# A change to a kernel

A Trainium2 kernel in Tile. Each change is traced through the code before it is run; then its result is given, and at the end why.

## The inputs

From the reference program:

~~~python
D_MODEL = 2048
BATCH = 1
SEQ = 256
DEPTH = 2
DEC_BATCH = 8
DEC_SEQ = 1
PAST_LEN = 2048
PAGE_SIZE = 128
N_MIXERS = 2
POOL_WINDOWS = (2, 4, 8, 16)
N_POOL_GROUPS = len(POOL_WINDOWS)
POOL_GROUP = D_MODEL // N_POOL_GROUPS
POOL_CTX = max(POOL_WINDOWS) - 1
GLA_HEADS = 4
GLA_KEY_DIM = D_MODEL // 2
GLA_VAL_DIM = D_MODEL
GLA_DK = GLA_KEY_DIM // GLA_HEADS
GLA_DV = GLA_VAL_DIM // GLA_HEADS
GLA_GATE_RANK = 16
GLA_GATE_TEMP = 16.0
GLA_CHUNK = 16
GLA_IN = 2 * GLA_KEY_DIM + 2 * GLA_VAL_DIM + GLA_GATE_RANK
D_FF = 4 * D_MODEL
LN_EPS = 1e-5
RMS_EPS = 1e-5
DN_ALPHA = (2 * DEPTH) ** 0.25
DN_BETA = (8 * DEPTH) ** -0.25
N_POOL_LAYERS = (DEPTH + 1) // 2
N_GLA_LAYERS = DEPTH // 2
kernel_name = "hybrid_pool_gla_deepnorm_step"
_drawn_inputs = setup_inputs
def setup_inputs(seed: int = 0) -> dict:
    key = jax.random.key(seed)
    ks = jax.random.split(key, 24)
    f32 = jnp.float32
    nrm = lambda k, shape, s: jax.random.normal(k, shape, f32) * s
    return {
        "x_prompt": nrm(ks[0], (BATCH, SEQ, D_MODEL), 1.0),
        "x_sample": nrm(ks[1], (DEC_BATCH, DEC_SEQ, D_MODEL), 1.0),
        "state_pool": nrm(ks[2], (N_POOL_LAYERS, DEC_BATCH, POOL_CTX, D_MODEL), 1.0),
        "state_gla": nrm(ks[3], (N_GLA_LAYERS, DEC_BATCH, GLA_HEADS, GLA_DK, GLA_DV), 0.5),
        "pool_w": nrm(ks[4], (N_POOL_LAYERS, N_POOL_GROUPS, POOL_GROUP, POOL_GROUP), POOL_GROUP ** -0.5 * DN_BETA),
        "pool_scale": 1.0 + nrm(ks[5], (N_POOL_LAYERS, D_MODEL), 0.1),
        "gla_w_in": nrm(ks[6], (N_GLA_LAYERS, D_MODEL, GLA_IN), D_MODEL ** -0.5),
        "gla_w_gate_up": nrm(ks[7], (N_GLA_LAYERS, GLA_GATE_RANK, GLA_KEY_DIM), GLA_GATE_RANK ** -0.5),
        "gla_gate_bias": nrm(ks[8], (N_GLA_LAYERS, GLA_KEY_DIM), 0.1),
        "gla_norm_w": 1.0 + nrm(ks[9], (N_GLA_LAYERS, GLA_DV), 0.1),
        "gla_w_out": nrm(ks[10], (N_GLA_LAYERS, GLA_VAL_DIM, D_MODEL), GLA_VAL_DIM ** -0.5 * DN_BETA),
        "ln_mix_g": 1.0 + nrm(ks[11], (DEPTH, D_MODEL), 0.1),
        "ln_mix_b": nrm(ks[12], (DEPTH, D_MODEL), 0.02),
        "mlp_w1": nrm(ks[13], (DEPTH, D_MODEL, D_FF), D_MODEL ** -0.5),
        "mlp_b1": nrm(ks[14], (DEPTH, D_FF), 0.02),
        "mlp_w2": nrm(ks[15], (DEPTH, D_FF, D_MODEL), D_FF ** -0.5 * DN_BETA),
        "mlp_b2": nrm(ks[16], (DEPTH, D_MODEL), 0.02),
        "ln_ffn_g": 1.0 + nrm(ks[17], (DEPTH, D_MODEL), 0.1),
        "ln_ffn_b": nrm(ks[18], (DEPTH, D_MODEL), 0.02),
    }
def setup_inputs(seed=0):
    import zlib
    import numpy as np
    out = dict(_drawn_inputs(seed))
    spreads = {}
    factors = {'gla_norm_w': 2.707, 'mlp_b1': 3.798}
    for name, (base, spread) in spreads.items():
        noise = np.random.default_rng([zlib.crc32(name.encode()), seed]).standard_normal(out[name].shape)
        drawn = base * np.exp(spread * noise) if base else spread * noise
        out[name] = __import__('jax').numpy.asarray(drawn.astype(out[name].dtype))
    for name, factor in factors.items():
        out[name] = (out[name] * factor).astype(out[name].dtype)
    return out
~~~

## The kernel

This version passes the check below.

~~~python
from contextlib import ExitStack
import concourse.bass as bass
import concourse.tile as tile
from concourse import mybir
F32 = mybir.dt.float32
F32R = mybir.dt.float32r
U8 = mybir.dt.uint8
AF = mybir.ActivationFunctionType
ALU = mybir.AluOpType
PSUM = bass.MemoryType.PSUM
P = 128
D = 2048
KT = D // P
NP = 256
NS = 8
N = NP + NS
NX = N + 2
DFF = 8192
NBLK = DFF // D
HEADS = 4
DK = 256
DV = 512
GATE_RANK = 16
CTX = 15
WINDOWS = (2, 4, 8, 16)
EPS = 1e-5
ALPHA = 4 ** 0.25
LEVELS = (1, 2, 4, 8, 16, 32, 64)
OFF = {}
_at = 0
for _n, _w in (("pool_scale", 16), ("mix_g0", 16), ("mix_b0", 16), ("ffn_g0", 16), ("ffn_b0", 16), ("mix_g1", 16),
               ("mix_b1", 16), ("ffn_g1", 16), ("ffn_b1", 16), ("b1_0", 64), ("b1_1", 64), ("b2_0", 16), ("b2_1", 16),
               ("gate_bias", 8), ("norm_w", 4)):
    OFF[_n] = _at
    _at += _w
NPAR = _at
def hybrid_step(tc, a, o, stop=None):
    nc = tc.nc
    with ExitStack() as ctx, tc.manual_schedule(engines={mybir.EngineType.PE}):
        _body(ctx, tc, nc, a, o, stop)
def _body(ctx, tc, nc, a, o, stop):
    V, S, PE, G = nc.vector, nc.scalar, nc.tensor, nc.gpsimd
    pool = lambda name, bufs, **kw: ctx.enter_context(tc.tile_pool(name=name, bufs=bufs, **kw))
    keep = pool("keep", 1)
    hp = pool("hp", 1)
    rawp = pool("raw", 2)
    wp = pool("wp", 6)
    work = pool("work", 6)
    acc = pool("acc", 4, space=PSUM)
    misc = pool("misc", 1, space=PSUM)
    def wtile():
        return work.tile([P, N], F32, name="wt")
    def bank(tag):
        return misc.tile([P, 512], F32, name=tag, bufs=2 if tag == "ma" else 1)
    par = keep.tile([P, NPAR], F32, name="par")
    ones = keep.tile([P, P], F32, name="ones")
    ident = keep.tile([P, P], F32, name="ident")
    epst = keep.tile([P, 1], F32, name="epst")
    lnr = keep.tile([P, N], F32, name="lnr")
    lnm = keep.tile([P, N], F32, name="lnm")
    lnq = keep.tile([P, N], F32, name="lnq")
    ZT = keep.tile([P, KT, N], F32, name="zt")
    Z = [ZT[:, t] for t in range(KT)]
    def prm(name, i):
        return par[:, OFF[name] + i:OFF[name] + i + 1]
    def hslot(s, i, shape, dt, name):
        return hp.tile(shape, dt, name=name, tag=f"{s}{i}")
    class Parts:
        def __init__(self, s, pairs=range(8)):
            self.s = s
            self.hi, self.lo = [None] * KT, [None] * KT
            self.pairs = {}
            for i in pairs:
                self.fresh(i)
        def fresh(self, i):
            th = hslot(self.s, i, [P, 2, NX], F32R, "hh")
            tl = hslot(self.s, 8 + i, [P, 2, NX], F32R, "hl")
            self.pairs[i] = th, tl
            for e in range(2):
                self.hi[2 * i + e], self.lo[2 * i + e] = th[:, e], tl[:, e]
        def pair(self, m):
            return self.pairs[m // 2]
    units = []
    def mlp_units(l):
        for b in range(NBLK):
            units.extend(a["w1"][l, b * KT + m] for m in range(KT))
            units.extend(a["w2"][l, b, m] for m in range(KT))
    mlp_units(0)
    gla_at = len(units)
    units.extend(a["win"][u] for u in range(48))
    units.extend(a["wout"][u] for u in range(KT))
    mlp_units(1)
    ready = {}
    state = {"next": 0, "use": 0}
    AHEAD = 2
    HALF = D // 2
    def stage():
        u = state["next"]
        state["next"] += 1
        raw = rawp.tile([P, D], F32, name="raw")
        nc.sync.dma_start(raw, units[u])
        parts = []
        for h in range(2):
            src = raw[:, h * HALF:(h + 1) * HALF]
            hi = wp.tile([P, HALF], F32R, name="whi")
            lo = wp.tile([P, HALF], F32R, name="wlo")
            S.copy(hi, src)
            V.tensor_tensor(lo, src, hi.bitcast(F32), op=ALU.subtract)
            parts.append((hi, lo))
        ready[u] = parts
    def next_unit():
        u = state["use"]
        state["use"] += 1
        while state["next"] < min(u + 1 + AHEAD, len(units)):
            stage()
        return ready.pop(u)
    def mm3(ps, whi, wlo, xh, xl, start, stop_):
        PE.matmul(ps, lhsT=whi, rhs=xh, start=start, stop=False)
        PE.matmul(ps, lhsT=whi, rhs=xl, start=False, stop=False)
        PE.matmul(ps, lhsT=wlo, rhs=xh, start=False, stop=stop_)
    background = []
    pending = []
    def slot():
        for e in list(pending):
            e[0] -= 1
            if e[0] <= 0:
                pending.remove(e)
                e[1]()
        for chain in list(background):
            if next(chain, "done") == "done":
                background.remove(chain)
    def later(n, fn):
        pending.append([n, fn])
    def project(x, ncol=N):
        w = next_unit()
        ps = acc.tile([P, NX], F32, name="ps")
        for k in range(KT):
            c = slice((k % 8) * P, (k % 8 + 1) * P)
            hi, lo = w[k // 8]
            mm3(ps[:, :ncol], hi[:, c], lo[:, c], x.hi[k][:, :ncol], x.lo[k][:, :ncol], k == 0, k == KT - 1)
            if k % 4 == 3:
                slot()
        return ps
    def split(x, m, src):
        S.copy(x.hi[m][:, :N], src)
        V.tensor_tensor(x.lo[m][:, :N], src, x.hi[m][:, :N].bitcast(F32), op=ALU.subtract)
    def rsqrt(out, v, y0, t):
        S.activation(y0, v, AF.Abs_reciprocal_sqrt, bias=epst)
        V.scalar_tensor_tensor(t, y0, -0.5, y0, ALU.mult, ALU.mult)
        V.scalar_tensor_tensor(t, v, EPS, t, ALU.add, ALU.mult)
        V.scalar_tensor_tensor(out, t, 1.5, y0, ALU.add, ALU.mult)
    class Norm:
        def __init__(self, name, x, by_pe=False):
            self.g, self.b = name.replace("_", "_g"), name.replace("_", "_b")
            self.x = x
            self.by_pe = by_pe
            self.n = 0
            self.met = 0
            self.done = 0
            self.sd, self.sq, self.c = lnm, lnq, lnr
            if x is not None:
                at = OFF[self.g]
                gb = par[:, at:at + 2 * KT].rearrange("p (c m) -> p m c", c=2)
                for m in range(0, KT, 2):
                    hi, lo = x.pair(m)
                    G.tensor_copy(hi[:, :, N:], gb[:, m:m + 2])
                    G.tensor_tensor(lo[:, :, N:], gb[:, m:m + 2], hi[:, :, N:].bitcast(F32), op=ALU.subtract)
        def add(self, ps, scale=1.0):
            m = self.n
            self.n += 1
            V.scalar_tensor_tensor(Z[m], ps[:, :N], scale, Z[m], ALU.mult, ALU.add)
            if m == 1:
                V.tensor_tensor(self.sd, Z[0], Z[1], op=ALU.add)
            elif 1 < m < 8:
                V.tensor_tensor(self.sd, self.sd, Z[m], op=ALU.add)
            if m == 7:
                later(1, self.centre)
            if m >= 8:
                self.gather(m)
        def centre(self):
            cp = bank("ma")[:, :N]
            PE.matmul(cp, lhsT=ones, rhs=self.sd, start=True, stop=True)
            S.mul(self.c, cp, 1.0 / 1024)
            for t in (8, 9):
                V.tensor_tensor(Z[t], Z[t], self.c, op=ALU.subtract)
            background.append(self.catch_up())
        def catch_up(self):
            for t in range(8):
                V.tensor_tensor(Z[t], Z[t], self.c, op=ALU.subtract)
                self.gather(t)
                if t + 10 < KT:
                    V.tensor_tensor(Z[t + 10], Z[t + 10], self.c, op=ALU.subtract)
                yield
                if not self.by_pe:
                    yield
        def gather(self, t):
            x = self.x
            if x is not None:
                S.mul(x.hi[t][:, :N], Z[t], prm(self.g, t))
                V.scalar_tensor_tensor(x.lo[t][:, :N], Z[t], prm(self.g, t), x.hi[t][:, :N].bitcast(F32), ALU.mult, ALU.subtract)
            self.met += 1
            if self.met == 1:
                S.activation(self.sq, Z[t], AF.Square)
            else:
                sq = wtile()
                S.activation(sq, Z[t], AF.Square)
                if self.met < KT:
                    V.tensor_tensor(self.sq, self.sq, sq, op=ALU.add)
                else:
                    self.last = sq
            if t == 9:
                V.tensor_tensor(self.sd, Z[8], Z[9], op=ALU.add)
            elif 9 < t < KT - 1:
                V.tensor_tensor(self.sd, self.sd, Z[t], op=ALU.add)
        def stats(self):
            assert self.met == KT
            p1, p2 = bank("ma")[:, :N], bank("mb")[:, :N]
            PE.matmul(p1, lhsT=ones, rhs=self.sd, start=True, stop=False)
            PE.matmul(p2, lhsT=ones, rhs=self.sq, start=True, stop=False)
            PE.matmul(p1, lhsT=ones, rhs=Z[KT - 1], start=False, stop=True)
            PE.matmul(p2, lhsT=ones, rhs=self.last, start=False, stop=True)
            t, v, y0 = wtile(), wtile(), wtile()
            S.activation(t, p1, AF.Square, scale=1.0 / D)
            V.scalar_tensor_tensor(v, p2, 1.0 / D, t, ALU.mult, ALU.subtract)
            rsqrt(lnr, v, y0, t)
            V.scalar_tensor_tensor(lnm, p1, 1.0 / D, lnr, ALU.mult, ALU.mult)
        def apply(self, m, out, scale, bias):
            V.tensor_tensor(Z[m], Z[m], lnr, op=ALU.mult)
            V.tensor_tensor(Z[m], Z[m], lnm, op=ALU.subtract)
            S.activation(out, Z[m], AF.Identity, scale=scale, bias=bias)
        def settled(self, m, x, l):
            y = wtile()
            self.apply(m, y, prm(self.g, m), prm(self.b, m))
            S.activation(Z[m], y, AF.Identity, scale=ALPHA, bias=prm(f"b2_{l}", m))
            split(x, m, y)
        def normalise(self, x):
            for m in range(KT):
                y = wtile()
                self.apply(m, y, prm(self.g, m), prm(self.b, m))
                split(x, m, y)
                self.done = m + 1
                yield
                yield
    def settle(ps, rows=P):
        col = work.tile([P, 2], F32, name="col")
        t = wtile()
        V.tensor_scalar(col[:rows], ps[:rows, N:NX], -1.0, None, ALU.mult)
        V.tensor_tensor(t[:rows], ps[:rows, :N], lnr[:rows], op=ALU.mult)
        V.scalar_tensor_tensor(t[:rows], lnm[:rows], col[:rows, 0:1], t[:rows], ALU.mult, ALU.add)
        return t[:rows], col[:rows, 1:2]
    def mlp(l, norm, x, h, nxt):
        later(2, norm.stats)
        for b in range(NBLK):
            for m in range(KT):
                bias = prm(f"b1_{l}", b * KT + m)
                if b == 0:
                    t, col = settle(project(x, NX))
                    V.tensor_tensor(col, bias, col, op=ALU.subtract)
                    S.activation(t, t, AF.Relu, bias=col)
                else:
                    t = wtile()
                    S.activation(t, project(x)[:, :N], AF.Relu, bias=bias)
                S.activation(t, t, AF.Square)
                split(h, m, t)
            if b == NBLK - 1:
                ln = Norm(f"ffn_{l}", nxt() if nxt else None)
            for m in range(KT):
                ps = project(h)
                if b == 0:
                    norm.settled(m, x, l)
                if b < NBLK - 1:
                    V.tensor_tensor(Z[m], Z[m], ps[:, :N], op=ALU.add)
                else:
                    ln.add(ps)
        return ln
    LA = ZT[:, 0:8]
    SCALE = 1.0 / 16.0
    def gla(gctx, norm, xp, x, hg):
        gp = gctx.enter_context(tc.tile_pool(name="gp", bufs=1))
        masks = gp.tile([P, 576], U8, name="masks")
        wup = gp.tile([P, HEADS * DK], F32, name="wup", tag="s0", bufs=3)
        nwh = gp.tile([P, 4], F32, name="nwh")
        mf = gp.tile([P, 576], F32, name="mf", tag="s0", bufs=3)
        nc.gpsimd.dma_start(mf, a["masks"])
        V.tensor_copy(masks, mf)
        nc.sync.dma_start(wup, a["wup"])
        V.tensor_scalar(nwh, par[:, OFF["norm_w"]:OFF["norm_w"] + 4], 0.5, None, ALU.mult)
        rr = [gp.tile([P, N], F32, name=f"rr{i}") for i in range(2)]
        sa = gp.tile([P, 8, NS], F32, name="sa")
        at = gp.tile([P, 3 * P], F32, name="at")
        qpad = gp.tile([P, 2, NS, 32], F32, name="qpad")
        kt_ = [gp.tile([P, 2, NP], F32, name=f"kt{i}") for i in range(2)]
        V.memset(at, 0.0)
        V.memset(qpad, 0.0)
        for t in kt_:
            V.memset(t, 0.0)
        wg = gp.tile([P, KT * 32], F32, name="wg", tag="st", bufs=2)
        low = gp.tile([P, N], F32, name="low", tag="st", bufs=2)
        nc.sync.dma_start(wg, a["wgk"])
        pick = gp.tile([2 * NS, NS], F32R, name="pick")
        G.tensor_tensor(pick, ident[:2 * NS, :NS], ident[:2 * NS, NS:2 * NS], op=ALU.add)
        def gate_low():
            ps = bank("mc")[:, :NX]
            for j in range(4):
                for e, part in enumerate((xp.hi, xp.lo)):
                    for g in range(4):
                        k = 4 * j + g
                        PE.matmul(ps[32 * g:32 * g + 32], lhsT=wg[:, 32 * k:32 * k + 32], rhs=part[k].bitcast(F32),
                                  start=j == 0 and e == 0, stop=j == 3 and e == 1, tile_position=(0, 32 * g))
            t, col = settle(ps)
            V.tensor_scalar(low, t, col, None, ALU.subtract)
        def gate_up():
            tc.keep_in_program_order(S.preload_act_table_set("natural_log_exp_and_others"))
            for t in range(8):
                yield
                while norm.done <= t:
                    yield
                ps = bank("ma")[:, :N]
                PE.matmul(ps, lhsT=wup[:, t * P:(t + 1) * P], rhs=low, start=True, stop=True)
                b = prm("gate_bias", t)
                e = wtile()
                S.activation(e, ps, AF.Abs, bias=b)
                S.activation(e, e, AF.Exp, scale=-1.0)
                S.activation(e, e, AF.Ln, bias=1.0)
                V.tensor_scalar(LA[:, t], ps, b, 0.0, ALU.add, ALU.min)
                V.tensor_tensor(LA[:, t], LA[:, t], e, op=ALU.subtract)
            S.activation(sa, LA[:, :, NP:], AF.Exp, scale=SCALE)
        def pairs(t, s):
            return t.rearrange("p h (g two s) -> p h g two s", two=2, s=s)
        def blocks(s):
            return at.rearrange("p (b c) -> p b c", b=3)
        class Head:
            def __init__(self, h):
                self.h = h
                self.la = LA[:, 2 * h:2 * h + 2]
                self.pre = self.la[:, :, :NP]
                if h:
                    self.k = hslot(hg, 2 * h, [P, 2, N], F32, "k")
                    self.q = hslot(hg, 2 * h + 1, [P, 2, N], F32, "q")
                else:
                    self.k = gp.tile([P, 2, N], F32, name="k0")
                    self.q = gp.tile([P, 2, N], F32, name="q0")
                self.vtok = None
                self.oT = ZT[:, (8, 12, 0, 4)[h]:(8, 12, 0, 4)[h] + 4]
                self.turned = 0
                self.attended = self.sampled = self.normed = False
                self.lag = {}
            def advance(self, s):
                p, f = pairs(self.pre, s), pairs(self.suf, s)
                shape = [P, 2, NP // (2 * s), s]
                ta = p[:, :, :, 0, s - 1:s].broadcast_to(shape)
                tb = p[:, :, :, 1, s - 1:s].broadcast_to(shape)
                V.tensor_tensor(f[:, :, :, 0], f[:, :, :, 0], tb, op=ALU.add)
                V.tensor_tensor(p[:, :, :, 1], p[:, :, :, 1], ta, op=ALU.add)
            def prepare(self, s, li):
                four = lambda t: t.rearrange("p (h g s) -> p h g s", h=2, s=s)
                ex = gp.tile([P, NP], F32, name="ex", bufs=2)
                qt = gp.tile([P, 2, P], F32, name="qt", bufs=2)
                S.activation(four(ex), pairs(self.pre, s)[:, :, :, 1], AF.Exp, scale=SCALE)
                V.tensor_tensor(qt.rearrange("p h (g s) -> p h g s", s=s), pairs(self.q[:, :, :NP], s)[:, :, :, 1],
                                four(ex), op=ALU.mult)
                kt = self.k
                if s > 1:
                    ey = gp.tile([P, NP], F32, name="ey", bufs=2)
                    S.activation(four(ey), pairs(self.suf, s)[:, :, :, 0], AF.Exp, scale=SCALE)
                    kt = kt_[li % 2]
                    V.tensor_tensor(pairs(kt, s)[:, :, :, 0], pairs(self.k[:, :, :NP], s)[:, :, :, 0], four(ey), op=ALU.mult)
                self.lag[li] = kt, qt
                self.advance(s)
            def product(self, s, li):
                kt, qt = self.lag.pop(li)
                sc = bank("ma")
                if s < P:
                    for b in range(2):
                        for hf in range(2):
                            PE.matmul(sc[:, b * 64:b * 64 + 64], lhsT=kt[:, hf, b * P:b * P + P],
                                      rhs=qt[:, hf, b * 64:b * 64 + 64], start=hf == 0, stop=hf == 1)
                    for b in range(2):
                        dst = at[:, 2 * b * P:(2 * b + 1) * P].rearrange("p (g two s) -> p g two s", two=2, s=s)[:, :, 1]
                        V.copy_predicated(dst, masks[:, li * 64:li * 64 + 64].rearrange("p (g s) -> p g s", s=s),
                                          sc[:, b * 64:b * 64 + 64].rearrange("p (g s) -> p g s", s=s))
                else:
                    for hf in range(2):
                        PE.matmul(sc[:, :P], lhsT=kt[:, hf, :P], rhs=qt[:, hf], start=hf == 0, stop=hf == 1)
                    S.copy(at[:, P:2 * P], sc[:, :P])
            def diagonal(self):
                sc = bank("ma")
                for b in range(2):
                    c = slice(b * P, b * P + P)
                    for hf in range(2):
                        PE.matmul(sc[:, c], lhsT=self.k[:, hf, c], rhs=self.q[:, hf, c], start=hf == 0, stop=hf == 1)
                for b in range(2):
                    V.copy_predicated(at[:, 2 * b * P:(2 * b + 1) * P], masks[:, 448:576], sc[:, b * P:b * P + P])
            def value(self, t, ps, raw):
                v = wtile()
                evacuate(v, ps, raw)
                vp = work.tile([P, 2 * NS], F32R, name="vp", bufs=4)
                V.tensor_copy(vp[:, :NS], v[:, NP:])
                V.tensor_tensor(vp[:, NS:], v[:, NP:], vp[:, :NS].bitcast(F32), op=ALU.subtract)
                def turn():
                    if t == 0:
                        self.vtok = [hslot(hg, 8 + 2 * self.h + b, [P, DV], F32, "vtok") for b in range(2)]
                        self.vs = gp.tile([2 * NS, DV], F32R, name="vs", bufs=2)
                    tp = bank("ma")
                    for b in range(2):
                        PE.transpose(tp[:, b * P:b * P + P], v[:, b * P:b * P + P], ident)
                    PE.transpose(tp[:2 * NS, NP:NP + P], vp.bitcast(F32), ident)
                    c = slice(t * P, t * P + P)
                    for b in range(2):
                        V.tensor_copy(self.vtok[b][:, c], tp[:, b * P:b * P + P])
                    S.copy(self.vs[:, c], tp[:2 * NS, NP:NP + P])
                    self.turned = t + 1
                if not raw:
                    later(2, turn)
                else:
                    self.turns = getattr(self, "turns", []) + [turn]
                    if t == 3:
                        for e, fn in enumerate(self.turns):
                            later(2 + e, fn)
            def attend(self, t):
                c = slice(t * P, t * P + P)
                ps = bank("ma")
                PE.matmul(ps[:, :NP], lhsT=self.vtok[0][:, c], rhs=at[:, :NP], start=True, stop=False)
                PE.matmul(ps[:, P:NP], lhsT=self.vtok[1][:, c], rhs=at[:, NP:], start=False, stop=True)
                S.copy(self.oT[:, t, :NP], ps[:, :NP])
            def chain(self):
                lv = list(enumerate(LEVELS + (P,)))
                self.suf = gp.tile([P, 2, NP], F32, name="suf")
                V.memset(self.suf, 0.0)
                self.prepare(1, 0)
                self.prepare(2, 1)
                yield
                yield
                self.diagonal()
                yield
                for li, s in lv:
                    self.product(s, li)
                    if li + 2 < len(lv):
                        self.prepare(lv[li + 2][1], li + 2)
                    yield
                    yield
                kd = kt_[0]
                S.activation(kd, self.suf, AF.Exp, scale=SCALE)
                V.tensor_tensor(kd, self.k[:, :, :NP], kd, op=ALU.mult)
                while self.turned < 4:
                    yield
                for t in range(4):
                    yield
                    self.attend(t)
                self.attended = True
                yield
                ktok = gp.tile([P, 2, 2, P], F32, name="ktok")
                tp = bank("ma")
                for b in range(2):
                    for hf in range(2):
                        c = (2 * b + hf) * P
                        PE.transpose(tp[:, c:c + P], kd[:, hf, b * P:b * P + P], ident)
                V.tensor_copy(ktok.rearrange("p b h c -> p (b h c)"), tp)
                yield
                for hf in range(2):
                    yield
                    ps = bank("ma")
                    for b in range(2):
                        PE.matmul(ps, lhsT=ktok[:, b, hf], rhs=self.vtok[b], start=b == 0, stop=b == 1)
                    st = gp.tile([P, DV], F32, name="st", bufs=2)
                    S.copy(st, ps)
                    nc.gpsimd.dma_start(o["ngp"][self.h, hf], st)
            def rms(self):
                ss = wtile()
                for t in range(4):
                    if t == 0:
                        S.activation(ss, self.oT[:, t], AF.Square)
                    else:
                        sq = wtile()
                        S.activation(sq, self.oT[:, t], AF.Square)
                        V.tensor_tensor(ss, ss, sq, op=ALU.add)
                yield
                yield
                ps = bank("ma")[:, :N]
                PE.matmul(ps, lhsT=ones, rhs=ss, start=True, stop=True)
                v, y0, t = wtile(), wtile(), wtile()
                self.r = rr[self.h % 2]
                V.tensor_scalar(v, ps, 1.0 / DV, None, ALU.mult)
                rsqrt(self.r, v, y0, t)
                for t in range(4):
                    V.scalar_tensor_tensor(self.oT[:, t], self.oT[:, t], nwh[:, t:t + 1], self.r, ALU.mult, ALU.mult)
                self.normed = True
                yield
            def samples(self):
                h = self.h
                s0s = {}
                def load(b):
                    s0s[b] = gp.tile([P, 2, DV], F32, name="s0", bufs=3)
                    nc.sync.dma_start(s0s[b], a["st"][h, b])
                    for hf in range(2):
                        S.mul(s0s[b][:, hf], s0s[b][:, hf], sa[:, 2 * h + hf, b:b + 1])
                load(0)
                load(1)
                while self.turned < 4:
                    yield
                for r in range(2):
                    V.tensor_copy(qpad[:, :, 4 * r:4 * r + 4, r], self.q[:, :, NP + 4 * r:NP + 4 * r + 4])
                yield
                op = bank("mb")
                def contract(b):
                    c, r = b % 4, b // 4
                    for hf in range(2):
                        PE.matmul(op[32 * c:32 * c + 32], lhsT=qpad[:, hf, b], rhs=s0s[b][:, hf],
                                  start=r == 0 and hf == 0, stop=r == 1 and hf == 1, tile_position=(0, 32 * c))
                for b in range(NS):
                    vb = bank("mc")
                    PE.matmul(vb, lhsT=pick[:, b:b + 1].broadcast_to([2 * NS, P]), rhs=self.vs, start=True, stop=True)
                    s0 = s0s[b]
                    for hf in range(2):
                        V.scalar_tensor_tensor(s0[:, hf], vb, self.k[:, hf, NP + b:NP + b + 1], s0[:, hf], ALU.mult, ALU.add)
                    nc.gpsimd.dma_start(o["ngs"][h, b], s0)
                    yield
                    yield
                    contract(b)
                    if b + 2 < NS:
                        load(b + 2)
                    yield
                os_ = gp.tile([P, DV], F32, name="os", tag="st", bufs=2)
                S.copy(os_, op)
                yield
                yield
                tp = bank("ma")
                for t in range(4):
                    PE.transpose(tp[:, t * P:t * P + P], os_[:, t * P:t * P + P], ident)
                tv = tp.rearrange("p (t c r) -> p t r c", t=4, c=4)
                V.tensor_copy(self.oT[:, :, NP:].rearrange("p t (r c) -> p t r c", r=2), tv[:, :, :2])
                self.sampled = True
            def gate(self, t, ps, gated):
                th = wtile()
                S.activation(th, ps[:, :N], AF.Tanh, scale=0.5)
                V.scalar_tensor_tensor(th, th, 1.0, ps[:, :N], ALU.add, ALU.mult)
                V.tensor_tensor(th, th, self.oT[:, t], op=ALU.mult)
                m = 4 * self.h + t
                split(gated, m, th)
        def wait_head(h, flag):
            while len(heads) <= h or not flag(heads[h]):
                yield
        def main_chain():
            yield from gate_up()
            background.append(sample_chain())
            while norm.done < KT:
                yield
            for h in range(HEADS):
                yield from wait_head(h, lambda x: x.ready)
                yield from heads[h].chain()
        def sample_chain():
            for h in range(HEADS):
                yield from wait_head(h, lambda x: x.ready)
                yield from heads[h].samples()
        def rms_chain():
            for h in range(HEADS):
                yield from wait_head(h, lambda x: x.sampled and x.attended)
                yield from heads[h].rms()
        def evacuate(dst, ps, raw, scale=1.0):
            if raw:
                t, col = settle(ps)
                V.tensor_scalar(dst, t, col, scale, ALU.subtract, ALU.mult)
            else:
                S.mul(dst, ps[:, :N], scale)
        heads = []
        gated = Parts(hg, ())
        later(2, norm.stats)
        for h in range(HEADS):
            raw = h == 0
            src, ncol = (xp, NX) if raw else (x, N)
            while h and norm.done < KT:
                slot()
            hd = Head(h)
            hd.ready = False
            heads.append(hd)
            for hf in range(2):
                ps = project(src, ncol)
                if h == 0 and hf == 0:
                    background.append(norm.normalise(x))
                evacuate(hd.k[:, hf], ps, raw)
            if h == 0:
                gate_low()
                background.append(main_chain())
                background.append(rms_chain())
            for hf in range(2):
                evacuate(hd.q[:, hf], project(src, ncol), raw, SCALE)
            hd.ready = True
            for t in range(4):
                hd.value(t, project(src, ncol), raw)
        for h in range(HEADS):
            for t in range(4):
                ps = project(x)
                while not heads[h].normed:
                    slot()
                if t == 0:
                    gated.fresh(2 * h)
                    gated.fresh(2 * h + 1)
                heads[h].gate(t, ps, gated)
        assert not background and not pending
        return gated
    xs = Parts("a")
    with tc.tile_pool(name="poolp", bufs=2) as pp:
        band, xt = {}, {}
        pw, px = {}, {}
        def load(g):
            pw[g] = pp.tile([P, D], F32, name="pw", bufs=3)
            xt[g] = pp.tile([P, 3, 4 * P], F32, name="xt")
            band[g] = pp.tile([P, 280], F32, name="band")
            nc.sync.dma_start(xt[g], a["xt"][g])
            nc.sync.dma_start(band[g], a["band"][g])
            nc.sync.dma_start(pw[g], a["pw"][g])
        def pooled(g):
            x, w = xt.pop(g), band.pop(g)
            for t in range(4):
                c = slice(t * P, t * P + P)
                m = 4 * g + t
                ps = bank("ma")[:, :N]
                PE.matmul(ps[:, :P], lhsT=x[:, 0, c], rhs=w[:, :P], start=True, stop=True)
                PE.matmul(ps[:, P:NP], lhsT=x[:, 1, c], rhs=w[:, 144:272], start=True, stop=False)
                PE.matmul(ps[:, P:P + 16], lhsT=x[:, 0, c], rhs=w[:, P:144], start=False, stop=True)
                PE.matmul(ps[:, NP:], lhsT=x[:, 2, c], rhs=w[:, 272:], start=True, stop=True)
                if t % 2 == 0:
                    px[m // 2] = hslot("b", m // 2, [P, 2, N], F32, "px")
                S.copy(px[m // 2][:, t % 2], ps)
                tp = bank("mb" if t % 2 else "mc")
                for e in range(3):
                    PE.transpose(tp[:, e * P:e * P + P], x[:, e, c], ident)
                S.mul(Z[m][:, :NP], tp[:, :NP], ALPHA)
                S.mul(Z[m][:, NP:], tp[:, 3 * P - NS:3 * P], ALPHA)
        def pool_products(g):
            w = pw.pop(g)
            for mt in range(4):
                ps = acc.tile([P, NX], F32, name="ps")
                for k in range(4):
                    c = slice((k * 4 + mt) * P, (k * 4 + mt + 1) * P)
                    PE.matmul(ps[:, :N], lhsT=w[:, c], rhs=px[2 * g + k // 2][:, k % 2], start=k == 0, stop=k == 3)
                slot()
                ln.add(ps, prm("pool_scale", 4 * g + mt))
        S.preload_act_table(AF.Abs_reciprocal_sqrt)
        load(0)
        nc.sync.dma_start(ident, a["ident"])
        nc.scalar.dma_start(par, a["par"])
        V.memset(ones, 1.0)
        V.memset(epst, EPS)
        load(1)
        pooled(0)
        ln = Norm("mix_0", xs, True)
        load(2)
        pooled(1)
        pool_products(0)
        load(3)
        stage()
        pooled(2)
        pooled(3)
        for g in range(1, 4):
            pool_products(g)
    nc.gpsimd.dma_start(o["npp"], a["xtail"])
    nc.gpsimd.dma_start(o["nps"], a["nps_src"])
    def dump(ln):
        ln.stats()
        m = 0
        for n in (4, 4, 4, 2, 2):
            z = ZT[:, m:m + n]
            V.tensor_tensor(z, z, lnr.unsqueeze(1).broadcast_to([P, n, N]), op=ALU.mult)
            V.tensor_tensor(z, z, lnm.unsqueeze(1).broadcast_to([P, n, N]), op=ALU.subtract)
            for t in range(m, m + n):
                S.activation(Z[t], Z[t], AF.Identity, scale=prm(ln.g, t), bias=prm(ln.b, t))
            nc.sync.dma_start(o["y"][m:m + n].rearrange("m p n -> p m n"), z)
            m += n
    if stop == "pool":
        return dump(ln)
    ln = mlp(0, ln, xs, Parts("b"), lambda: Parts("a"))
    if stop == "mlp0":
        return dump(ln)
    with ExitStack() as gctx:
        xr = Parts("b")
        gated = gla(gctx, ln, ln.x, xr, "a")
    for m in range(KT):
        S.mul(Z[m], xr.hi[m][:, :N].bitcast(F32), ALPHA)
        V.scalar_tensor_tensor(Z[m], xr.lo[m][:, :N].bitcast(F32), ALPHA, Z[m], ALU.mult, ALU.add)
    xs = Parts("b")
    tc.keep_in_program_order(S.preload_act_table(AF.Abs_reciprocal_sqrt))
    ln = Norm("mix_1", xs)
    for m in range(KT):
        ln.add(project(gated))
    if stop == "gla":
        return dump(ln)
    ln = mlp(1, ln, xs, Parts("a"), None)
    dump(ln)
def outputs():
    return {"y": (KT, P, N), "npp": (CTX, D), "nps": (NS, CTX, D), "ngp": (HEADS, 2, P, DV), "ngs": (HEADS, NS, P, 2, DV)}
def layout(i):
    import numpy as np
    c = np.ascontiguousarray
    r = {}
    xp, xs = i["x_prompt"][0], i["x_sample"][:, 0]
    sp = i["state_pool"][0]
    rows = np.concatenate([xp, sp.reshape(NS * CTX, D), xs])
    r["xt"] = c(rows.reshape(3, P, 4, 4 * P).transpose(2, 1, 0, 3))
    band = np.zeros((4, P, 280), np.float32)
    for g, w in enumerate(WINDOWS):
        full = np.zeros((NP, NP), np.float32)
        for t in range(NP):
            n = min(t + 1, w)
            full[t + 1 - n:t + 1, t] = np.float32(1.0 / n)
            full[t, t] = np.float32(1.0 / n - 1.0)
        band[g, :, :144] = full[:P, :144]
        band[g, :, 144:272] = full[P:, P:]
        for b in range(NS):
            band[g, (b + 1) * CTX - (w - 1):(b + 1) * CTX, 272 + b] = np.float32(1.0 / w)
            band[g, NS * CTX + b, 272 + b] = np.float32(1.0 / w - 1.0)
    r["band"] = band
    r["xtail"] = c(xp[NP - CTX:])
    r["nps_src"] = c(np.concatenate([sp[:, 1:], xs[:, None]], axis=1))
    r["pw"] = c(i["pool_w"][0].reshape(4, 4, P, 4 * P).transpose(0, 2, 1, 3)).reshape(4, P, D)
    tiles = lambda w, n: c(w.reshape(KT, P, n, P).transpose(2, 1, 0, 3)).reshape(n, P, D)
    r["w1"] = np.stack([tiles(w, DFF // P) for w in i["mlp_w1"]])
    r["w2"] = c(i["mlp_w2"].reshape(2, NBLK, KT, P, KT, P).transpose(0, 1, 4, 3, 2, 5)).reshape(2, NBLK, KT, P, D)
    w = i["gla_w_in"][0]
    cols = []
    for h in range(HEADS):
        cols += [(1024 + h * DK, DK), (h * DK, DK), (2048 + h * DV, DV)]
    cols.append((4096, HEADS * DV))
    r["win"] = np.concatenate([tiles(w[:, s:s + n], n // P) for s, n in cols])
    wgk = np.zeros((P, KT, 32), np.float32)
    wgk[:, :, :GATE_RANK] = w[:, 6144:].reshape(KT, P, GATE_RANK).transpose(1, 0, 2)
    r["wgk"] = wgk.reshape(P, KT * 32)
    wup = np.zeros((4, 32, HEADS * DK), np.float32)
    wup[:, :GATE_RANK] = i["gla_w_gate_up"][0]
    r["wup"] = wup.reshape(P, HEADS * DK)
    r["wout"] = tiles(i["gla_w_out"][0], KT)
    par = np.zeros((P, NPAR), np.float32)
    def put(name, v):
        n = v.size // P
        par[:, OFF[name]:OFF[name] + n] = v.reshape(n, P).T
    put("pool_scale", i["pool_scale"][0])
    for l in range(2):
        put(f"mix_g{l}", i["ln_mix_g"][l])
        put(f"mix_b{l}", i["ln_mix_b"][l])
        put(f"ffn_g{l}", i["ln_ffn_g"][l])
        put(f"ffn_b{l}", i["ln_ffn_b"][l])
        put(f"b1_{l}", i["mlp_b1"][l])
        put(f"b2_{l}", i["mlp_b2"][l])
    put("gate_bias", i["gla_gate_bias"][0])
    put("norm_w", i["gla_norm_w"][0])
    r["par"] = par
    r["ident"] = np.eye(P, dtype=np.float32)
    t = np.arange(P)
    m = np.zeros((P, 576), np.float32)
    for li, s in enumerate(LEVELS):
        qi = t[(t // s) % 2 == 1]
        m[:, li * 64:li * 64 + 64] = ((t[:, None] // s) % 2 == 0) & (t[:, None] // (2 * s) == qi[None] // (2 * s))
    m[:, 448:] = np.eye(P)
    r["masks"] = m
    s0 = i["state_gla"][0].reshape(NS, HEADS, 2, P, DV)
    r["st"] = c(s0.transpose(1, 0, 3, 2, 4))
    return r
def kernel(**inputs):
    import numpy as _np
    import concourse.bacc as _bacc
    from concourse.bass_utils import run_bass_kernel_spmd as _run
    arrays = {f"in_{k}": v for k, v in layout({k: _np.asarray(v) for k, v in inputs.items()}).items()}
    nc = _bacc.Bacc("TRN2", target_bir_lowering=False, num_devices=1)
    ins = {k[3:]: nc.dram_tensor(k, v.shape, mybir.dt.from_np(v.dtype), kind="ExternalInput").ap() for k, v in arrays.items()}
    outs = {k: nc.dram_tensor(f"out_{k}", s, F32, kind="ExternalOutput").ap() for k, s in outputs().items()}
    with tile.TileContext(nc) as tc:
        hybrid_step(tc, ins, outs)
    res = _run(nc, [arrays], core_ids=[0]).results[0]
    r = {k: res[f"out_{k}"] for k in outputs()}
    y = _np.ascontiguousarray(r["y"].reshape(D, N).T)
    ngs = _np.ascontiguousarray(r["ngs"].transpose(1, 0, 3, 2, 4)).reshape(1, NS, HEADS, DK, DV)
    return (y[:NP].reshape(1, NP, D), y[NP:].reshape(NS, 1, D), r["npp"].reshape(1, 1, CTX, D),
            r["ngp"].reshape(1, 1, HEADS, DK, DV), r["nps"].reshape(1, NS, CTX, D), ngs)
~~~

## The check

Each version is built for the chip and then run in the instruction-level simulator with its race detector on. The run must end, and the outputs must be finite and agree with the reference within bounds. A version can fail by a data race, a semaphore race, a deadlock, NaN or inf, wrong values, a read of memory that it has not written, or a refusal by the build. The simulator fills memory that was never written with NaN and refuses most reads of bytes that still belong to an earlier tile. Tile gives a tile its slot at its first write; tiles of one tag take their slots in the order in which the code first writes them, while other ready work may be reordered; a deadlock over slots is found when the kernel is built.

## Change 1, to the kernel above

~~~diff
--- before.py
+++ after.py
@@ -150,10 +150,11 @@
         V.scalar_tensor_tensor(t, v, EPS, t, ALU.add, ALU.mult)
         V.scalar_tensor_tensor(out, t, 1.5, y0, ALU.add, ALU.mult)
     class Norm:
-        def __init__(self, name, x, by_pe=False):
+        def __init__(self, name, x, ahead=1):
             self.g, self.b = name.replace("_", "_g"), name.replace("_", "_b")
             self.x = x
-            self.by_pe = by_pe
+            self.ahead = ahead
+            self.shifted = 8
             self.n = 0
             self.met = 0
             self.done = 0
@@ -177,21 +178,24 @@
                 later(1, self.centre)
             if m >= 8:
                 self.gather(m)
+                self.shift(m + 1 + self.ahead)
         def centre(self):
             cp = bank("ma")[:, :N]
             PE.matmul(cp, lhsT=ones, rhs=self.sd, start=True, stop=True)
             S.mul(self.c, cp, 1.0 / 1024)
-            for t in (8, 9):
+            self.shift(8 + self.ahead)
+            background.append(self.catch_up())
+        def shift(self, upto):
+            while self.shifted <= min(upto, KT - 1):
+                t = self.shifted
                 V.tensor_tensor(Z[t], Z[t], self.c, op=ALU.subtract)
-            background.append(self.catch_up())
+                self.shifted += 1
         def catch_up(self):
             for t in range(8):
                 V.tensor_tensor(Z[t], Z[t], self.c, op=ALU.subtract)
                 self.gather(t)
-                if t + 10 < KT:
-                    V.tensor_tensor(Z[t + 10], Z[t + 10], self.c, op=ALU.subtract)
-                yield
-                if not self.by_pe:
+                yield
+                if self.ahead:
                     yield
         def gather(self, t):
             x = self.x
@@ -516,10 +520,10 @@
                     nc.gpsimd.dma_start(o["ngs"][h, b], s0)
                     yield
                     yield
+                    yield
                     contract(b)
                     if b + 2 < NS:
                         load(b + 2)
-                    yield
                 os_ = gp.tile([P, DV], F32, name="os", tag="st", bufs=2)
                 S.copy(os_, op)
                 yield
@@ -609,9 +613,9 @@
             nc.sync.dma_start(xt[g], a["xt"][g])
             nc.sync.dma_start(band[g], a["band"][g])
             nc.sync.dma_start(pw[g], a["pw"][g])
-        def pooled(g):
-            x, w = xt.pop(g), band.pop(g)
-            for t in range(4):
+        def pooled(g, tiles):
+            x, w = xt[g], band[g]
+            for t in tiles:
                 c = slice(t * P, t * P + P)
                 m = 4 * g + t
                 ps = bank("ma")[:, :N]
@@ -637,23 +641,24 @@
                 slot()
                 ln.add(ps, prm("pool_scale", 4 * g + mt))
         S.preload_act_table(AF.Abs_reciprocal_sqrt)
-        load(0)
         nc.sync.dma_start(ident, a["ident"])
         nc.scalar.dma_start(par, a["par"])
         V.memset(ones, 1.0)
         V.memset(epst, EPS)
+        load(0)
         load(1)
-        pooled(0)
-        ln = Norm("mix_0", xs, True)
-        load(2)
-        pooled(1)
-        pool_products(0)
-        load(3)
-        stage()
-        pooled(2)
-        pooled(3)
-        for g in range(1, 4):
+        pooled(0, range(4))
+        ln = Norm("mix_0", xs, 0)
+        for g in range(4):
+            if g < 3:
+                pooled(g + 1, (0,))
             pool_products(g)
+            if g < 3:
+                pooled(g + 1, (1, 2, 3))
+            if g < 2:
+                load(g + 2)
+            if g == 1:
+                stage()
     nc.gpsimd.dma_start(o["npp"], a["xtail"])
     nc.gpsimd.dma_start(o["nps"], a["nps_src"])
     def dump(ln):
~~~

### Trace

1. Inventory, hunk by hunk.
 - `Norm.__init__`: `by_pe` becomes `ahead=1`, and `self.shifted = 8` is new.
 - `add`: for m >= 8, `self.shift(m + 1 + self.ahead)` follows `gather(m)`.
 - `centre`: the loop over (8, 9) becomes `self.shift(8 + self.ahead)`. `shift` subtracts `self.c` (lnr) from Z tiles.
 - `catch_up`: the `t + 10` subtraction is gone, and the second yield now depends on `ahead`.
 - `samples`: one yield moves from after `load(b + 2)` to before `contract(b)`. This touches banks mb and mc and tag s0.
 - `pooled(g, tiles)`: a partial tile list, with `xt[g]` and `band[g]` no longer popped.
 - Pool prologue: `load(0)` moves behind the ident and par DMAs and the memsets, and the group order is rewritten. This touches xt and band (2 slots), pw (3), the px tags b0..b7, and banks ma, mb and mc.

2. Names. `by_pe` was read only in `catch_up`, which now reads `self.ahead`. The calls `Norm(f"ffn_{l}", ...)` and `Norm("mix_1", xs)` take ahead=1, and `Norm("mix_0", xs, 0)` takes 0. The method `shift` and the attribute `shifted` do not clash. `pooled` is always called with a tuple or range. Nothing is left undefined.

3. Is every Z[8..15] centred exactly once and before its own add when ahead=1? `add(7)` registers `later(1, self.centre)`, which fires in the first slot of project 8, before `add(8)`. `shift(9)` handles Z[8] and Z[9], leaving shifted=10. `add(8)` calls shift(10) for Z[10], and `add(9)` calls shift(11). A middle trip, `add(12)`, calls shift(14). `add(13)` handles Z[15]. `add(14)` and `add(15)` are capped by `min(upto, KT - 1)` with shifted=16, so they do nothing. Each tile is subtracted once, at least one add ahead. The guard on `self.shifted` rules out doubles.

4. The same question for ahead=0, in the pool phase. `pool_products` calls `slot()` before `ln.add`. `add(7)` is the last act of products(1), so centre runs in the slot of products(2) mt=0, and shift(8) handles Z[8]. Then `add(8)` scales and adds into a centred Z[8], and shift(9) follows. `add(11)` calls shift(12), which touches Z[12] while group 3 is only partly pooled.

5. Is Z[12] written by then? Before products(2), the loop at g=2 calls `pooled(3, (0,))`, whose `S.mul(Z[m][:, :NP], ...)` and `S.mul(Z[m][:, NP:], ...)` fill m=12 over all 264 columns. The shift therefore reads initialised data, and no later S.mul overwrites the subtraction. Z[13] is shifted in `add(12)`, after `pooled(3, (1, 2, 3))`. Z[8..11] are complete after g=1. With ahead=1 here, `add(11)` would have touched Z[13] too early, but the call passes 0.

6. Does catch_up finish its gathers? With ahead=0 there is one yield per t. The slot that runs centre also copies `background` after the pending loop, so t=0 runs there. Slots for m=9..15 run t=1..7. `gather(7)` precedes `gather(15)`, so met reaches 16 at tile 15, `self.last` is its square, and sd holds Z[8]..Z[14]. That matches `stats`, which adds Z[15] separately, while the centred Z[0..7] sum to zero. With ahead=1, sixteen slots are used of the 32 in projects 8..15. `assert self.met == KT` holds, since stats fires two slots later still.

7. Lifetime of c. `self.c` is lnr. Its last readers are shift(15) in `add(14)` or `add(13)` and the last catch_up step, all traced before stats writes lnr through rsqrt. `self.sd` is rewritten at t == 9, after the centre matmul that read it. These are ordinary tracked tile accesses.

8. Pool slots. Order: load(0), load(1), pooled(0), then at g=0 pooled(1,0), products(0), pooled(1,1..3), load(2). xt and band have two slots, and load(2) takes group 0's, whose readers are all earlier. load(3) follows pooled(2,...) and takes group 1's slot, read by pooled(1) only. pw has three: load(3) needs pw[0], last read in products(0). No access to an old handle follows a reuse, so no wait points forward. Does keeping `xt[g]` in the dict hold a slot? `s0s` in `samples` keeps eight handles over three slots in the same way, so the dict reference is not what frees it.

9. px. `pooled(g+1, (0,))` allocates px[2g+2] and writes half 0. t=1 finds the same handle in the dict and writes half 1; t=2 allocates the next pair. products(g+1) reads both only after the remaining three tiles. The tags b0..b7 are used once each until `Parts("b")`.

10. PSUM in the pool phase. Each `pooled` tile completes its ma group and its transposes before another matmul group starts, and products use acc. Splitting falls between tiles, so no accumulation group is cut. centre's ma bank comes between whole groups and has its `S.mul` reader next. The Trainium skill's PSUM page warns that two groups open at once in one bank and quadrant cannot both use `first_mm`; none are open together here.

11. Moved `load(0)`. ident and par come first. pooled(0) is still traced after all three loads, ident and the memsets, so each has a writer before its first read. `Norm("mix_0")` reads par after its DMA.

12. samples. Before: yield, yield, contract, load, yield. After: yield, yield, yield, contract, load. Both take three slots per b. For b=0, vb, the updates and the DMA run, then contract(0) three slots later, load(2), and vb for b=1 in the same slot using s0s[1], loaded at the start. For b=5, load(7) uses the slot of b=4, whose contract and output DMA are already issued. At b=7, contract(7) falls where the trailing yield used to resume, so `S.copy(os_, op)` lands in the same slot as before and follows it in program order. The transposes and `sampled` keep their slot, so the rms chain and the final `assert not background and not pending` see the same counts.

13. Could the s0 or st rotation lock? At load(b+2), the live s0 tiles are b+1 and perhaps b, making at most three with the new one. The older tile's readers precede it on PE and on the gpsimd DMA. vb in mc is freed by V ops already traced. os_ and the two st tiles share two slots, but an st is freed by its own DMA, which waits on nothing later. There is no cycle.

14. Weighing. No fault was found. The riskiest new access is the shift of Z[12] in `add(11)` while group 3 is partly pooled; `pooled(g + 1, (0,))` ahead of `pool_products(g)` closes it. The remaining risk is an unseen slot or schedule interaction in the rearranged pool phase. The forecast is a pass.

Verdict before the run: it passes the check (chance of passing: 92 in 100).

### Result

The version passed the check.

## Why change 1 passed

A near version read memory that it had not written, or went out of bounds:

~~~text
RuntimeError: Attempt to read data for sbuf tensor zt_85 (id: 13) accessed memory that's uninitialized
~~~

From that version to this one:

~~~diff
--- before.py
+++ after.py
@@ -151,8 +151,9 @@
         V.scalar_tensor_tensor(out, t, 1.5, y0, ALU.add, ALU.mult)
     class Norm:
-        def __init__(self, name, x, by_pe=False):
+        def __init__(self, name, x, ahead=1):
             self.g, self.b = name.replace("_", "_g"), name.replace("_", "_b")
             self.x = x
-            self.by_pe = by_pe
+            self.ahead = ahead
+            self.shifted = 8
             self.n = 0
             self.met = 0
@@ -178,19 +179,22 @@
             if m >= 8:
                 self.gather(m)
+                self.shift(m + 1 + self.ahead)
         def centre(self):
             cp = bank("ma")[:, :N]
             PE.matmul(cp, lhsT=ones, rhs=self.sd, start=True, stop=True)
             S.mul(self.c, cp, 1.0 / 1024)
-            for t in (8, 9):
+            self.shift(8 + self.ahead)
+            background.append(self.catch_up())
+        def shift(self, upto):
+            while self.shifted <= min(upto, KT - 1):
+                t = self.shifted
                 V.tensor_tensor(Z[t], Z[t], self.c, op=ALU.subtract)
-            background.append(self.catch_up())
+                self.shifted += 1
         def catch_up(self):
             for t in range(8):
                 V.tensor_tensor(Z[t], Z[t], self.c, op=ALU.subtract)
                 self.gather(t)
-                if t + 10 < KT:
-                    V.tensor_tensor(Z[t + 10], Z[t + 10], self.c, op=ALU.subtract)
-                yield
-                if not self.by_pe:
+                yield
+                if self.ahead:
                     yield
         def gather(self, t):
@@ -645,5 +649,5 @@
         load(1)
         pooled(0, range(4))
-        ln = Norm("mix_0", xs, True)
+        ln = Norm("mix_0", xs, 0)
         for g in range(4):
             if g < 3:
~~~

The place most open to breakage is the centring of group 3's `Z` tiles, because the new pool order runs `pool_products(2)` with only `pooled(3, (0,))` done, so only `Z[12]` of that group is written. The case is decided by the code's trace order: a tile must be filled by `S.mul(Z[m][:, :NP], ...)` and `S.mul(Z[m][:, NP:], ...)` before its subtraction.

With `ahead=0`, `self.shift(m + 1 + self.ahead)` reaches `Z[12]` in `add(11)`. `Z[13]` waits for `add(12)`, after `pooled(g + 1, (1, 2, 3))`.

The near version had `if t + 10 < KT:` in `catch_up`, one step per slot under `by_pe`. `centre` fires in the slot before `add(8)`, and t=0 runs in that same slot. The slot before `add(11)` therefore runs t=3 and subtracts from `Z[13]`, which no instruction had written. The message names `zt_85`, the tile named "zt", as read uninitialized. It gives no index, so `Z[13]` is the likely tile.

In the older kernel the same line was safe: `pooled(2)` and `pooled(3)` both preceded the products of groups 1 to 3.

On a chip. No chip run of this version is shown, and a pass in the simulator leaves that open.

The trace in hindsight. Step 5 decided it, with step 4: the furthest shift in group 2 is `Z[12]`, already filled, and the next waits for `add(12)`. It also saw that a reach one tile longer would meet an unwritten `Z[13]`.

Step 3 is false in "at least one add ahead": `Z[8]` is centred in the first slot of project 8, with no add between that and `add(8)`. Step 6 is false in "stats fires two slots later still" for the last norm: `dump` calls `ln.stats()` directly. Neither changes the result, as `met` is 16 in both paths.

The pass settles, for the simulator, the doubt in step 14 over the rearranged pool phase and the rotation in step 13.

To carry over. When production of tiles is split and interleaved with their use, list for each background step the furthest tile index it touches and the call that first writes that tile, slot by slot.
